# A change to a kernel

A Trainium2 kernel in Tile. Each change is traced through the code before it is run; then its result is given, and at the end why.

## The inputs

From the reference program:

~~~python
D_MODEL = 1024
BATCH = 1
SEQ = 1024
DEPTH = 1
D_CONV = D_MODEL
CONV_A_WIDTH = 3
EXPAND = 2
D_INNER = EXPAND * D_MODEL
HEAD_DIM = 64
N_HEADS = D_INNER // HEAD_DIM
N_GROUPS = 4
D_STATE = 128
SSD_CONV_WIDTH = 4
CHUNK = 128
D_XBC = D_INNER + 2 * N_GROUPS * D_STATE
D_FF = 2816
FFN_CONV_WIDTH = 3
N_IN = 2 * D_MODEL + 3 * D_CONV + D_INNER + D_XBC + N_HEADS
EPS = 1e-5
DT_MIN = 1e-3
DT_MAX = 1e-1
kernel_name = "hybrid_shortconv_ssd_gated_merge_convffn"
_drawn_inputs = setup_inputs
def setup_inputs(seed: int = 0) -> dict:
    key = jax.random.key(seed)
    ks = jax.random.split(key, 24)
    f32 = jnp.float32
    def nrm(k, shape, scale):
        return jax.random.normal(k, shape, f32) * scale
    dt0 = jnp.exp(jax.random.uniform(ks[9], (DEPTH, N_HEADS), f32)
                  * (np.log(DT_MAX) - np.log(DT_MIN)) + np.log(DT_MIN))
    dt_bias = dt0 + jnp.log(-jnp.expm1(-dt0))
    return {
        "x": nrm(ks[0], (BATCH, SEQ, D_MODEL), 1.0),
        "norm_mix_w": 1.0 + nrm(ks[1], (DEPTH, D_MODEL), 0.02),
        "w_in": nrm(ks[2], (DEPTH, D_MODEL, N_IN), D_MODEL ** -0.5),
        "conv_a_w": nrm(ks[3], (DEPTH, CONV_A_WIDTH, D_CONV), CONV_A_WIDTH ** -0.5),
        "w_a_out": nrm(ks[4], (DEPTH, D_CONV, D_MODEL), D_CONV ** -0.5),
        "ssd_conv_w": nrm(ks[5], (DEPTH, SSD_CONV_WIDTH, D_XBC), SSD_CONV_WIDTH ** -0.5),
        "ssd_conv_b": nrm(ks[6], (DEPTH, D_XBC), 0.02),
        "dt_bias": dt_bias,
        "a_log": jnp.log(jax.random.uniform(ks[7], (DEPTH, N_HEADS), f32, 1.0, 16.0)),
        "d_skip": 1.0 + nrm(ks[8], (DEPTH, N_HEADS), 0.02),
        "ssd_norm_w": 1.0 + nrm(ks[10], (DEPTH, D_INNER), 0.02),
        "w_s_out": nrm(ks[11], (DEPTH, D_INNER, D_MODEL), D_INNER ** -0.5),
        "w_o": nrm(ks[12], (DEPTH, D_MODEL, D_MODEL), D_MODEL ** -0.5),
        "norm_ffn_w": 1.0 + nrm(ks[13], (DEPTH, D_MODEL), 0.02),
        "w_up": nrm(ks[14], (DEPTH, D_MODEL, 2 * D_FF), D_MODEL ** -0.5),
        "ffn_conv_w": nrm(ks[15], (DEPTH, FFN_CONV_WIDTH, D_FF), FFN_CONV_WIDTH ** -0.5),
        "ffn_conv_b": nrm(ks[16], (DEPTH, D_FF), 0.02),
        "w_down": nrm(ks[17], (DEPTH, D_FF, D_MODEL), D_FF ** -0.5),
        "final_norm_w": 1.0 + nrm(ks[18], (D_MODEL,), 0.02),
    }
def setup_inputs(seed=0):
    import zlib
    import numpy as np
    out = dict(_drawn_inputs(seed))
    spreads = {}
    factors = {'ssd_conv_b': 4.161,
     'd_skip': 8.0,
     'ssd_norm_w': 5.981,
     'norm_ffn_w': 4.302,
     'ffn_conv_b': 6.617,
     'final_norm_w': 2.902}
    for name, (base, spread) in spreads.items():
        noise = np.random.default_rng([zlib.crc32(name.encode()), seed]).standard_normal(out[name].shape)
        drawn = base * np.exp(spread * noise) if base else spread * noise
        out[name] = __import__('jax').numpy.asarray(drawn.astype(out[name].dtype))
    for name, factor in factors.items():
        out[name] = (out[name] * factor).astype(out[name].dtype)
    return out
~~~

## The kernel

This version passes the check below. Parts that the changes do not touch are left out, as marked.

~~~python
from contextlib import ExitStack
import concourse.bass as bass
import concourse.tile as tile
from concourse import mybir
from concourse._compat import with_exitstack
from concourse.masks import make_identity
F32 = mybir.dt.float32
F32R = mybir.dt.float32r
AF = mybir.ActivationFunctionType
ALU = mybir.AluOpType
PSUM = bass.MemoryType.PSUM
DRAM = bass.MemoryType.DRAM
P = 128
SEQ = 1024
DM = 1024
HALF = 512
NK = DM // P
NG = 4
NH = 32
HG = NH // NG
HD = 64
DFF = 2816
NFF = DFF // P
KF = NFF // 2
NCH = SEQ // P
EPS = 1e-5
GA, GS, BA, CA, VA, ZZ, XB, BB, CB = 0, 8, 16, 24, 32, 40, 56, 72, 76
NIN = 80 * P
NRAW, NW, NBIG, NB4, NC2, NT2, NROW = 4, 13, 14, 3, 6, 1, 6
LO_DVE = ("t1", "b22")
NWAT = 1
BEFORE = (
    ("xb", 16), ("z", 0), ("xb", 20), ("xb", 0), ("z", 2), ("xb", 2),
)
BESIDE = (
# ... lines 36 to 41 left out
STAGES = LOAD_M, LOAD_IN, DECAY, TRANS, LOAD_Z, DIAG, SQUARES, NORM = -9, -9, -6, -4, -3, 0, 3, 6
AHEAD = 300
LATE, LATE4, FIN4 = 2, 4, 2
def f32(ap):
    return ap.bitcast(F32)
@with_exitstack
def tile_block(
# ... lines 49 to 51 left out
    norm_mix_w: bass.AP,
    w_in: bass.AP,
    w_dt: bass.AP,
    conv_a_w: bass.AP,
# ... lines 56 to 71 left out
):
    nc = tc.nc
    pe, dve, act, pool, sp = nc.tensor, nc.vector, nc.scalar, nc.gpsimd, nc.sync
    def mkpool(name, bufs, **kw):
        return ctx.enter_context(tc.tile_pool(name=name, bufs=bufs, **kw))
    cst = mkpool("cst", 1)
    wp = mkpool("wp", 1)
    big = mkpool("big", 1)
    scr = mkpool("scr", 1)
# ... lines 81 to 83 left out
    scm = mixer.enter_context(tc.tile_pool(name="scm", bufs=1))
    cur = {"b4": scm, "n": NB4}
    def big_tile(name, dt=F32, shape=(P, 4, HALF)):
        return big.tile(list(shape), dt, tag="big", name=name, bufs=NBIG)
    def s4(name):
        return scr.tile([P, SEQ + 4], F32, tag="s4", name=name, bufs=3)
    def b4(name, shape=(P, SEQ)):
        return cur["b4"].tile(list(shape), F32, tag="b4", name=name, bufs=cur["n"])
    def extra_tile(name, dt=F32, shape=(P, 4, HALF)):
        return cur["x"].tile(list(shape), dt, tag="x", name=name, bufs=4)
    def c2(name, dt=F32):
        return scr.tile([P, HALF], dt, tag="c2", name=name, bufs=NC2)
    def t2(name):
        return scr.tile([P, HALF], F32, tag="t2", name=name, bufs=NT2)
    def w2(name, dt=F32R):
        return wp.tile([P, HALF], dt, tag="w", name=name, bufs=NW)
    def row(name, w=2 * P):
        return cur["row"].tile([P, w], F32, tag="row", name=name, bufs=NROW)
    def tiny(name, w=1):
        return scr.tile([P, w], F32, tag="tiny", name=name, bufs=12)
    def mm_tile(name):
        return psm.tile([P, HALF], F32, tag="mm", name=name)
    def sd_tile(name):
        return psm.tile([P, HALF], F32, tag="sd", name=name)
    def const(shape, name, src=None):
        t = cst.tile(shape, F32, name=name)
        if src is not None:
            sp.dma_start(t, src)
        return t
    def split(v, hi, lo, eng=None):
        act.copy(hi, v)
        (eng or pool).tensor_tensor(lo, v, f32(hi), op=ALU.subtract)
    def wsplit(v, name, eng=None):
        hi, lo = w2(f"h_{name}"), w2(f"l_{name}")
        split(v, hi, lo, eng)
        return hi, lo
    def load(src, name, pool=None):
        raw = (pool or wp).tile([P, 1024], F32, tag="raw", name=f"raw_{name}", bufs=2 if pool else NRAW)
        sp.dma_start(raw, src)
        return raw
    halves = [slice(0, HALF), slice(HALF, SEQ)]
    ident = const([P, P], "ident")
    make_identity(nc, ident)
# ... lines 127 to 131 left out
    def rms_rows(src, wb, name, dst, junk=None):
        ss = tiny(f"ss_{name}")
        act.activation(dst if junk is None else junk, src, AF.Square, accum_out=ss)
        rs = tiny(f"rs_{name}")
        dve.tensor_scalar(rs, ss, 1.0 / DM, EPS, op0=ALU.mult, op1=ALU.add)
        r = tiny(f"r_{name}")
        pows.append(pool.tensor_tensor(r, rs, nhalf, op=ALU.pow))
        dve.scalar_tensor_tensor(dst, src, r, wb, op0=ALU.mult, op1=ALU.mult)
    def transposed(v, name, f=sd_tile):
        pts = []
        for q in range(2):
            pt = (sd_tile, f)[q](f"pt{q}_{name}")
            for k in range(4):
                kk = 4 * q + k
                pe.transpose(pt[:, k * P : (k + 1) * P], v[:, kk * P : (kk + 1) * P], ident)
            pts.append(pt.rearrange("p (k t) -> p k t", k=4))
        return pts
    COMBOS = ("a11", "a12", "a22", "s1", "s2", "s3", "s4")
    def operand(name, first=True):
        names = COMBOS[:2] if first else COMBOS[2:]
        return {
            c: (big_tile(f"{name}{c}h", F32R), big_tile(f"{name}{c}l", F32R)) for c in names
        }
    def fill_first(A, v, t, name):
        ts = slice(t * P, (t + 1) * P)
        for pt, c in zip(transposed(v, name), ("a11", "a12")):
            split(pt, A[c][0][:, :, ts], A[c][1][:, :, ts], dve)
    def fill_second(A, v, t, name, own=None):
        pts = transposed(v, f"{name}{t}", mm_tile)
        ts = slice(t * P, (t + 1) * P)
        def blocks(a):
            return a.rearrange("p (k t) -> p k t", k=4)
        def put(c, val, eng=dve):
            split(val, A[c][0][:, :, ts], A[c][1][:, :, ts], eng)
        def whole(c, o):
            hi, lo = (f32(a[:, :, ts]) for a in A[c])
            pool.tensor_tensor(o, hi, lo, op=ALU.add)
            return o
        s1, a21 = (blocks(v[:, h]) for h in halves)
        act.copy(s1, pts[1])
        dve.tensor_tensor(s1, s1, pts[0], op=ALU.add)
        put("s1", s1)
        act.copy(a21, pts[0])
        put("a22", pts[1])
        yield
        a11 = whole("a11", blocks(c2(f"a11{name}{t}")))
        dve.tensor_tensor(s1, s1, a11, op=ALU.subtract)
        put("s2", s1)
        dve.tensor_tensor(a21, a11, a21, op=ALU.subtract)
        put("s3", a21, pool)
        yield
        a12 = c2(f"a12{name}{t}") if own is None else own.tile(
            [P, HALF], F32, tag="own", name=f"own{name}{t}", bufs=4
        )
        a12 = whole("a12", blocks(a12))
        dve.tensor_tensor(a12, a12, s1, op=ALU.subtract)
        put("s4", a12)
        yield
    def in_turn(gens):
        for _ in range(3):
            for g in gens:
                next(g)
    def product(ps, c, w, start=True, stop=True, held=False):
        hi, lo = (t.rearrange("p (k c) -> p k c", k=4) for t in w)
        n = 0
        for wt, ct in ((hi, c[0]), (hi, c[1]), (lo, c[0])):
            for k in range(4):
                pe.matmul(
                    ps, wt[:, k, :], ct[:, k, :],
                    start=(start and n == 0), stop=(stop and n == 11), skip_group_check=held,
                )
                n += 1
    class Pair:
        def __init__(self, A, src1, src2, name, d1=None, d2=None, done=None, pool=None, r1=None):
            self.A, self.src2, self.name = A, src2, name
            self.d1, self.d2, self.done = d1, d2, done
            if r1 is None:
                r1 = load(src1, f"1{name}", pool)
            else:
                sp.dma_start(r1, src1)
            self.r1 = r1
            self.started, self.on_dve = False, LO_DVE
        def prod(self, c, v, nm, ps=None):
            name = self.name
            new = ps is None
            if new:
                ps = (sd_tile if nm == "b21" else mm_tile)(f"p{nm}{name}")
            eng = dve if nm in self.on_dve else pool
            product(ps, self.A[c], wsplit(v, f"{nm}{name}", eng), new, held=True)
            tick()
            return ps
        def first(self, late=False, hold=True, place=None):
            self.started = True
            p = self.prod("a11", self.r1[:, :HALF], "b11")
            d1 = None if self.d1 is None else self.d1[:, :HALF]
            if place is None:
                place = (d1 if hold else c2(f"m1{self.name}"), d1)
            self.m1, self.c11 = place
            act.copy(self.m1, p)
            self.hold, self.u = hold, p if hold else None
            p = self.prod("a12", self.r1[:, HALF:], "b21")
            dve.tensor_tensor(self.c11, self.m1, p, op=ALU.add)
            if not late:
                self.operands()
        def operands(self):
            name = self.name
            r1, r2 = self.r1, load(self.src2, f"2{name}")
            (b11, b21), (b12, b22) = ([r[:, h] for h in halves] for r in (r1, r2))
            self.t1, self.t2, self.t3, self.t4, self.b22 = b11, t2(f"t2{name}"), b12, b21, b22
            pool.tensor_tensor(self.t1, b12, b11, op=ALU.subtract)
            pool.tensor_tensor(self.t2, b22, self.t1, op=ALU.subtract)
            pool.tensor_tensor(self.t3, b22, b12, op=ALU.subtract)
            pool.tensor_tensor(self.t4, b21, self.t2, op=ALU.subtract)
        def so_far(self, o, c, w, nm):
            if self.hold:
                act.copy(o, self.prod(c, w, nm, self.u))
            else:
                dve.tensor_tensor(o, self.m1, self.prod(c, w, nm), op=ALU.add)
                self.m1 = o
        def s2(self):
            self.u2 = c2(f"u2{self.name}")
            self.so_far(self.u2, "s2", self.t2, "t2")
        def s1(self):
            self.v = self.prod("s1", self.t1, "t1")
        def s3(self):
            u3 = c2(f"u3{self.name}")
            self.so_far(u3, "s3", self.t3, "t3")
            dve.tensor_tensor(self.d2[:, HALF:], u3, self.v, op=ALU.add)
        def a22(self):
            self.so_far(self.d1[:, HALF:], "a22", self.t4, "t4")
        def s4(self):
            self.prod("s4", self.b22, "b22", self.v)
            dve.tensor_tensor(self.d2[:, :HALF], self.u2, self.v, op=ALU.add)
            self.done()
    last = [None]
    def then(p):
        q, last[0] = last[0], p
        if p is None:
            q.a22()
            q.s4()
        elif p.started:
            p.s1()
            if q is not None:
                q.a22()
            p.s2()
            if q is not None:
                q.s4()
            p.s3()
        else:
            p.first()
            q.a22()
            p.s2()
            q.s4()
            p.s1()
            p.s3()
    slots, clock = {}, [None]
    def tick():
        if clock[0] is not None:
            clock[0] += 1
            for f in slots.pop(clock[0], ()):
                f()
    xd_ = [dram.tile([P, 10, SEQ], F32, name=f"ssd_in{g}") for g in range(NG)]
    tad = dram.tile([P, NK, SEQ], F32, name="tad")
    gad = dram.tile([P, NK, SEQ], F32, name="gad")
    gsd = dram.tile([P, NK, SEQ], F32, name="gsd")
    mad = dram.tile([P, NK, SEQ], F32, name="mad")
    acd = dram.tile([2, P, P], F32, name="acd")
    yd, rd = {}, {}
    for g in range(NG):
        for hf in range(2):
            yd[g, hf] = dram.tile([P, 4, HALF], F32, name=f"yd{g}{hf}")
            rd[g, hf] = dram.tile([HALF], F32, name=f"rd{g}{hf}")
    ead = dram.tile([2, P, P], F32, name="ead")
    ced = dram.tile([P, 2], F32, name="ced")
    hd = dram.tile([NCH, P, DM], F32, name="hd")
    gd = dram.tile([NFF, P, SEQ], F32, name="gd")
    s3d = dram.tile([KF, P, HALF], F32, name="s3d")
    s21d = dram.tile([KF, P, SEQ], F32, name="s21d")
    s4d = dram.tile([KF, P, HALF], F32, name="s4d")
    td = dram.tile([KF, 4, P, HALF], F32, name="td")
    QT = 2 * P
    zeros = const([P, 4], "zeros")
    dve.memset(zeros, 0.0)
    nw = s4("nw_mix")[:, :DM]
    xs = []
    for t in range(0, NCH, 2):
        xt = big_tile(f"x{t}", shape=(P, 2, DM))
        for i in range(2):
            sp.dma_start(xt[:, i, :], x[(t + i) * P : (t + i + 1) * P, :])
            xs.append(xt[:, i, :])
            if t + i == NWAT:
                sp.dma_start(nw, norm_mix_w.unsqueeze(0).to_broadcast([P, DM]))
    U = operand("u")
    def u_norm(t):
        rms_rows(xs[t], nw, f"x{t}", xs[t], s4(f"sq{t}")[:, :DM])
    for t in range(4):
        u_norm(t)
        fill_first(U, xs[t], t, f"u{t}")
    rows_ = ExitStack()
    tk = scm.tile([P, 3, 2, 4, NH], F32, name="tk")
    cdb = scm.tile([P, 4, NH, 2], F32, name="cdb")
    tri = scm.tile([P, P], F32, name="tri")
    pool.memset(tri, 1.0)
    pool.affine_select(
        out=tri, in_=tri, compare_op=ALU.is_ge, fill=0.0, base=0,
        pattern=[[1, P]], channel_multiplier=-1,
    )
    cur["row"] = rows_.enter_context(tc.tile_pool(name="rowp", bufs=1))
    dt_ps = sd_tile("ps_dt")[:, :QT]
    dt_n = 0
    def dt_weights(v, nm):
        res = []
        for k in range(0, 4, 2):
            hi, lo = (
                w2(f"wdt{nm}{k}{s}")[:, : 2 * 224].rearrange("p (k c) -> p k c", k=2)
                for s in "hl"
# ... lines 348 to 352 left out
            split(v[:, k : k + 2, :], hi[:, :, 96:128], lo[:, :, 96:128], dve)
            res.append((hi, lo))
        return res
    def dt_add(w, c, qs):
        nonlocal dt_n
        for q in qs:
            ts = slice((q % 2) * QT, (q % 2 + 1) * QT)
            for wi, ci in ((0, 0), (0, 1), (1, 0)):
                for k in range(4):
                    pe.matmul(
                        dt_ps, w[k // 2][wi][:, k % 2, 96 - 32 * q : 224 - 32 * q],
                        U[c][ci][:, k, ts], start=(dt_n == 0), stop=(dt_n == 95),
                    )
                    dt_n += 1
    wdt = row("wdt").rearrange("p (k c) -> p k c", k=NK)
    sp.dma_start(wdt, w_dt)
    dt1 = dt_weights(wdt[:, :4, :], "1")
    dt_add(dt1, "a11", (0, 1))
    dt2 = dt_weights(wdt[:, 4:, :], "2")
    dt_add(dt2, "a12", (0, 1))
    wdf = row("wdf").rearrange("p (k c) -> p k c", k=NK)[:, :4, :]
    pool.tensor_tensor(wdf, wdt[:, 4:, :], wdt[:, :4, :], op=ALU.subtract)
    head, fills = [], []
    U.update(operand("u", False))
    for t in range(4, 8):
        u_norm(t)
    for j in range(4):
        t = 4 + j
        fills.append(fill_second(U, xs[t], j, "u", cur["row"]))
        next(fills[j])
        if j == 3:
            continue
        late = {} if j == 2 else {"pool": cur["row"]}
        d1 = s4("gt4")[:, :SEQ] if j == 2 else b4(f"gt{2 * j}")
        p = Pair(U, w_in[GA + 2 * j], w_in[GA + 2 * j + 1], f"g{GA + 2 * j}", d1, **late)
        p.first(True, False)
        head.append(p)
    for p in head[:2]:
        p.operands()
    for _ in range(2):
        for f in fills:
            next(f)
    scw = const([P, 24, 4], "scw", ssd_conv_w)
    scb = const([P, 24], "scb", ssd_conv_b)
    dtb = const([P, 1], "dtb", dt_bias)
    nega = const([P, 1], "nega", a_log)
    act.activation(nega, nega, AF.Exp)
    dve.tensor_scalar(nega, nega, -1.0, None, op0=ALU.mult)
    caw = const([P, NK, 3], "caw", conv_a_w)
    fcw = const([P, NFF, 3], "fcw", ffn_conv_w)
    fcb = const([P, NFF], "fcb", ffn_conv_b)
    dsk = const([P, NH // 2], "dsk", d_skip)
    wns = const([P, NH // 2], "wns", ssd_norm_w)
    ones = const([P, P], "ones")
    dve.memset(ones, 1.0)
    def decays(ps):
        zt = row("zt")
        dve.tensor_scalar(zt, ps, dtb, None, op0=ALU.add)
        ee = row("ee")
        act.activation(ee, zt, AF.Abs)
        act.activation(ee, ee, AF.Exp, scale=-1.0)
        s1 = row("s1")
        dve.tensor_scalar(s1, ee, 2.0, None, op0=ALU.add)
        dve.reciprocal(s1, s1)
        dve.tensor_tensor(s1, ee, s1, op=ALU.mult)
        s2 = ee
        dve.tensor_tensor(s2, s1, s1, op=ALU.mult)
        pp = row("pp")
        dve.tensor_scalar(pp, s2, 1.0 / 15, None, op0=ALU.mult)
        for k in (13, 11, 9, 7, 5, 3):
            dve.scalar_tensor_tensor(pp, pp, 1.0 / k, s2, op0=ALU.add, op1=ALU.mult)
        dve.scalar_tensor_tensor(pp, pp, 1.0, s1, op0=ALU.add, op1=ALU.mult)
        dve.tensor_scalar(zt, zt, 0.0, None, op0=ALU.max)
        dtv = s1
        dve.scalar_tensor_tensor(dtv, pp, 2.0, zt, op0=ALU.mult, op1=ALU.add)
        la = zt
# ... lines 429 to 439 left out
        ac3 = ac.rearrange("h (c l) -> h c l", c=2)
        ea = row("ea")
        act.activation(ea, ac, AF.Exp)
        for c in range(2):
            sp.dma_start(ead[c], ea[:, c * P : (c + 1) * P])
        dd = la
        dve.tensor_tensor(
            dd.rearrange("h (c l) -> h c l", c=2),
            ac3[:, :, P - 1 : P].to_broadcast([P, 2, P]), ac3, op=ALU.subtract,
        )
        act.activation(dd, dd, AF.Exp)
# ... lines 451 to 459 left out
        for b, arrs in enumerate(((ac, dtv), (dd,))):
            w = len(arrs) * QT
            pt = sd_tile(f"tkp{b}")[:, :w]
            for a, arr in enumerate(arrs):
                for c in range(2):
                    o = (2 * a + c) * P
                    pe.transpose(pt[:, o : o + P], arr[:, c * P : (c + 1) * P], ident)
            act.copy(tkf[:, b * HALF : b * HALF + w], pt)
    def ssd_slot(t):
        return (t // 4, t % 4) if t < 16 else ((t - 16) % 4, 4 + (t - 16) // 4)
    def taps(cv, ci, w, b):
        n = w.shape[1]
        act.activation(
            cv, ci[:, n - 1 : n - 1 + SEQ], AF.Identity, scale=w[:, n - 1 : n], bias=b
        )
        for j in range(n - 1):
            dve.scalar_tensor_tensor(
                cv, ci[:, j : j + SEQ], w[:, j : j + 1], cv, op0=ALU.mult, op1=ALU.add
            )
    def conv4(ci, t):
        cv = b4(f"cv{t}")
        taps(cv, ci, scw[:, t, :], scb[:, t : t + 1])
        act.activation(cv, cv, AF.Silu)
        g, slot = ssd_slot(t)
        act.dma_start(xd_[g][:, slot, :], cv)
    def xbc_pair(t):
        cis = [s4(f"xbc{t + i}") for i in range(2)]
        for ci in cis:
            pool.memset(ci[:, 0:3], 0.0)
        d = [ci[:, 3 : 3 + SEQ] for ci in cis]
        def done():
            for i in range(2):
                conv4(cis[i], t + i)
        then(Pair(U, w_in[XB + t], w_in[XB + t + 1], f"xb{t}", *d, done))
    def z_pair(t):
        zs = [b4(f"z{t + i}") for i in range(2)]
        def done():
            for i, z in enumerate(zs):
                act.activation(z, z, AF.Silu)
                act.dma_start(xd_[(t + i) // 4][:, 6 + (t + i) % 4, :], z)
        then(Pair(U, w_in[ZZ + t], w_in[ZZ + t + 1], f"z{t}", *zs, done))
    taken = {}
    def ca_pair(i):
        cc = b4(f"cc{i}")
        pr = s4(f"pr{i}")
        pool.memset(pr[:, 0:2], 0.0)
        pv = pr[:, 2 : 2 + SEQ]
        def done():
            dve.tensor_tensor(pv, pv, cc, op=ALU.mult)
            dve.tensor_scalar(cc, pv, caw[:, i, 2:3], None, op0=ALU.mult)
            for j in range(2):
                dve.scalar_tensor_tensor(
                    cc, pr[:, j : j + SEQ], caw[:, i, j : j + 1], cc, op0=ALU.mult, op1=ALU.add
                )
            taken[i] = cc
        then(Pair(U, w_in[CA + i], w_in[VA + i], f"cv{i}", cc, pv, done))
    def ba_pair(i0):
        bs = [s4(f"ba{i0 + i}")[:, :SEQ] for i in range(2)]
        def done():
            for i in range(2):
                cc = taken.pop(i0 + i)
                dve.tensor_tensor(cc, cc, bs[i], op=ALU.mult)
                sp.dma_start(tad[:, i0 + i, :], cc)
        then(Pair(U, w_in[BA + i0], w_in[BA + i0 + 1], f"ba{i0}", *bs, done))
    def gate_pair(b, dst, j):
        gt = [b4(f"gt{b + j + i}") for i in range(2)]
        then(Pair(
            U, w_in[b + j], w_in[b + j + 1], f"g{b + j}", *gt, lambda: gates_done(gt, dst, j)
        ))
    def gates_done(gts, dst, j):
        for i, gt in enumerate(gts):
            act.activation(gt, gt, AF.Tanh, scale=0.5)
            act.dma_start(dst[:, j + i, :], gt)
    for i, p in enumerate(head):
        if i == 2:
            p.operands()
        p.d2 = b4(f"gt{2 * i + 1}")
        p.done = lambda p=p, i=i: gates_done((p.d1, p.d2), gad, 2 * i)
        then(p)
    dt_add(dt1, "s1", (2, 3))
    dt3 = dt_weights(wdf, "3")
    dt_add(dt3, "a22", (2, 3))
    decays(dt_ps)
    rows_.close()
    ssp = mixer.enter_context(tc.tile_pool(name="ssp", bufs=1))
    def heads(t):
        return t.rearrange("p (h d) -> p h d", h=HG)
    def tiles(t):
        return t.rearrange("p (j l) -> p j l", j=4)
    states, decayed, stats = {}, {}, {}
    def ssd_chunk(s):
        g, c = divmod(s, NCH)
        nm = f"{g}_{c}"
# ... lines 553 to 557 left out
        m = ssp.tile([P, HG, P], F32, tag="m", name=f"m{nm}", bufs=2)
        act.dma_start(m, acd[cc, hq].unsqueeze(0).to_broadcast([P, HG, P]))
        yield
        inp = ssp.tile([P, 6, P], F32, tag="in", name=f"in{nm}", bufs=2)
# ... lines 562 to 589 left out
        bk = ssp.tile([P, P], F32, tag="bk", name=f"bk{nm}", bufs=1)
        act.copy(bk, pb)
        cb = ssp.tile([P, P], F32, tag="cb", name=f"cb{nm}", bufs=1)
# ... lines 593 to 602 left out
        zt = ssp.tile([P, 4, P], F32, tag="z", name=f"zt{nm}", bufs=2)
# ... lines 604 to 623 left out
        dve.tensor_tensor(xt, xt, tiles(pd), op=ALU.add)
# ... lines 625 to 627 left out
        if c < NCH - 1:
            if st is None:
                st = states[g] = ssp.tile([P, HALF], F32, tag="st", name=f"st{g}", bufs=1)
# ... lines 631 to 633 left out
        if c < NCH - 2:
            q1, c1 = (c + 1) // 2, (c + 1) % 2
            decayed[g] = sn = ssp.tile([P, HALF], F32, tag="sn", name=f"sn{nm}", bufs=1)
# ... lines 637 to 646 left out
        sums = ssp.tile([P, P], F32, tag="ss", name=f"ss{nm}", bufs=1)
# ... lines 648 to 657 left out
        if c % 4 == 3:
            pr = sd_tile(f"pr{nm}")[:4, :P]
            pe.transpose(pr, r, ident)
            rr = ssp.tile([P, P], F32, tag="ss", name=f"rr{nm}", bufs=1)
# ... lines 662 to 664 left out
    def at(n, f):
        slots.setdefault(n, []).append(f)
    NS = NG * NCH
# ... lines 668 to 672 left out
    def run(kind, i):
        if kind == "xb":
            xbc_pair(i)
        elif kind == "z":
            z_pair(i)
        elif kind == "ca":
            ca_pair(i)
        elif kind == "ba":
            ba_pair(i)
        else:
            gate_pair(*((GA, gad) if kind == "ga" else (GS, gsd)), i)
# ... lines 684 to 694 left out
    def sub(o, p, q, eng=dve):
        eng.tensor_tensor(o, p, q, op=ALU.subtract)
    def add(o, p, q, eng=dve):
        eng.tensor_tensor(o, p, q, op=ALU.add)
    def w_sums(k):
        r, r2 = (s4(f"wd{f}{k}")[:, :SEQ] for f in range(2))
        for f, t in enumerate((r, r2)):
            sp.dma_start(t, w_down[f * KF + k])
        b11, b12 = (r[:, h] for h in halves)
        b21, b22 = (r2[:, h] for h in halves)
        sub(b11, b12, b11)
        sub(b12, b22, b12, pool)
        sub(b22, b22, b11)
        sub(b21, b22, b21, pool)
        for i, t in enumerate((b11, b22, b12, b21)):
            sp.dma_start(td[k, i], t)
    def ta_half(hf, res):
        for q in range(2):
            new = extra_tile if hf and q else big_tile
            hi, lo = new(f"tah{hf}{q}", F32R), new(f"tal{hf}{q}", F32R)
            res.append((hi, lo))
            tt = (extra_tile if hf else big_tile)(f"ta{hf}{q}")
            for k in range(0, 4, 2):
                ks = slice(k, k + 2)
                sp.dma_start(tt[:, ks, :], tad[:, 4 * q + k : 4 * q + k + 2, halves[hf]])
                split(tt[:, ks, :], hi[:, ks, :], lo[:, ks, :], dve)
                yield
    def y_a(hf, ta, beside):
        sl = halves[hf]
        for j in range(NK):
            raw = load(w_a_out[j], f"wa{hf}{j}")
            ps = mm_tile(f"ya{hf}{j}")
            for q in range(2):
                w = wsplit(raw[:, halves[q]], f"wa{hf}{j}{q}", pool if q else dve)
                product(ps, ta[q], w, start=q == 0, stop=q == 1)
            gh = c2(f"ga{hf}{j}")
            sp.dma_start(gh, gad[:, j, sl])
            dve.scalar_tensor_tensor(gh, gh, 1.0, ps, op0=ALU.add, op1=ALU.mult)
            sp.dma_start(mad[:, j, sl], gh)
            beside(j)
    def y_half(hf, res):
        for g in range(NG):
            rb = c2(f"rb{hf}{g}")
            sp.dma_start(
                rb,
                rd[g, hf].unsqueeze(0).to_broadcast([P, HALF]),
            )
            hi, lo = big_tile(f"yh{hf}{g}", F32R), big_tile(f"yl{hf}{g}", F32R)
            res.append((hi, lo))
            yt = (extra_tile if hf else big_tile)(f"y{hf}{g}")
            sp.dma_start(yt, yd[g, hf])
            for j in range(0, 4, 2):
# ... lines 747 to 752 left out
                split(raw, hi[:, j : j + 2, :], lo[:, j : j + 2, :], dve)
                yield
    def s_out(hf, ys, beside):
        sl = halves[hf]
        mg = []
        for q in range(2):
            new = extra_tile if hf and q else big_tile
            mg.append((new(f"mh{hf}{q}", F32R), new(f"ml{hf}{q}", F32R)))
        for j in range(NK):
            ps = mm_tile(f"so{hf}{j}")
            for kk in range(2):
                raw = load(w_s_out[kk * NK + j], f"ws{hf}{j}{kk}")
                for i in range(2):
                    g = 2 * kk + i
                    w = wsplit(raw[:, halves[i]], f"ws{hf}{j}{g}", pool if i else dve)
                    product(ps, ys[g], w, start=g == 0, stop=g == NG - 1)
            gs, ma = c2(f"gs{hf}{j}"), c2(f"ma{hf}{j}")
            sp.dma_start(gs, gsd[:, j, sl])
            sp.dma_start(ma, mad[:, j, sl])
# ... lines 772 to 777 left out
    hs = {}
    nwf = s4("nw_ffn")[:, :DM]
    sp.dma_start(nwf, norm_ffn_w.unsqueeze(0).to_broadcast([P, DM]))
    def out_proj(mg, t0, nt, parts=(0, 1)):
        for n in parts:
            ns = slice(n * HALF, (n + 1) * HALF)
            pss = [(sd_tile if n == 1 and nt == 4 else mm_tile)(f"wo{n}{t0 + t}") for t in range(nt)]
            for kp in range(4):
                raw = load(w_o[4 * n + kp], f"wo{n}{t0}{kp}")
                ws = [
                    wsplit(
                        raw[:, i * HALF : (i + 1) * HALF], f"wo{n}{t0}{kp}{i}",
                        dve if i == 1 else pool,
                    )
                    for i in range(2)
                ]
                for t in range(nt):
                    tt = (t0 + t) % 4
                    ts = slice(tt * P, (tt + 1) * P)
                    for i in range(2):
                        k = 2 * kp + i
                        mh, ml = (a[:, k % 4, ts] for a in mg[k // 4])
                        wh, wl = ws[i]
                        pe.matmul(pss[t], mh, wh, start=k == 0, stop=False)
                        pe.matmul(pss[t], mh, wl, start=False, stop=False)
                        pe.matmul(pss[t], ml, wh, start=False, stop=k == NK - 1)
            for t in range(nt):
                ht = hs[t0 + t][:, ns]
                dve.scalar_tensor_tensor(ht, pss[t], 0.5, ht, op0=ALU.mult, op1=ALU.add)
    def load_x(hf):
        for tp in range(2):
            t0 = 4 * hf + 2 * tp
            ht = extra_tile(f"h{t0}", shape=(P, 2, DM))
            sp.dma_start(ht, x[t0 * P : (t0 + 2) * P, :].rearrange("(t p) c -> p t c", t=2))
            hs[t0], hs[t0 + 1] = ht[:, 0, :], ht[:, 1, :]
    def v_norm(t):
        v = hs[t]
        sp.dma_start(hd[t], v)
        ss = [tiny(f"vs{t}{n}") for n in range(2)]
        for n in range(2):
            act.activation(c2(f"vq{t}{n}"), v[:, halves[n]], AF.Square, accum_out=ss[n])
        rs = tiny(f"rs_v{t}")
        add(rs, ss[0], ss[1])
        dve.tensor_scalar(rs, rs, 1.0 / DM, EPS, op0=ALU.mult, op1=ALU.add)
        r = tiny(f"r_v{t}")
        pows.append(pool.tensor_tensor(r, rs, nhalf, op=ALU.pow))
        dve.scalar_tensor_tensor(v, v, r, nwf, op0=ALU.mult, op1=ALU.mult)
        return v
    def all_sums():
        for k in range(KF):
            w_sums(k)
            yield
    def beside(*gens):
        return lambda j: [next(g, None) for g in gens]
    sums = all_sums()
    ta0, ta1, ys0, ys1 = [], [], [], []
    for _ in ta_half(0, ta0):
        pass
    yh = y_half(0, ys0)
    y_a(0, ta0, beside(yh, yh))
    mg0 = s_out(0, ys0, beside(ta_half(1, ta1), sums))
    yh = y_half(1, ys1)
    y_a(1, ta1, beside(yh, yh, sums))
    load_x(0)
    out_proj(mg0, 0, 4)
    def fill_beside(j):
        if j % 2 == 0:
            fill_first(V, v_norm(j // 2), j // 2, f"v{j // 2}")
    V = operand("v")
    mg = s_out(1, ys1, fill_beside)
    load_x(1)
    V.update(operand("v", False))
    def v_second(t):
        v = v_norm(t)
        return fill_second(V, v, t - 4, "v")
    out_proj(mg, 4, 2)
    out_proj(mg, 6, 2, (0,))
    in_turn([v_second(t) for t in (4, 5)])
    out_proj(mg, 6, 2, (1,))
    EARLY = 4
    cis, ffn = {}, {}
    def ci_tile(i):
        cis[i] = ci = s4(f"fci{i}")
        pool.memset(ci[:, 0:2], 0.0)
        return ci[:, 2 : 2 + SEQ]
    def ffn_pair(i):
        place, kw = None, {}
        if 2 <= i < EARLY:
            xt = extra_tile(f"fx{i}")
            kw["r1"] = xt[:, 0:2, :].rearrange("p k t -> p (k t)")
            place = (xt[:, 2, :], xt[:, 3, :])
        else:
            kw["d1"] = ci_tile(i)
        ffn[i] = p = Pair(V, w_up[i], w_up[NFF + i], f"up{i}", **kw)
        if i < EARLY:
            p.on_dve = LO_DVE + ("b11", "b21")
            p.first(True, False, place)
    def ffn_place(i):
        p = ffn[i]
        if p.d1 is None:
            p.d1 = ci_tile(i)
            act.copy(p.d1[:, :HALF], p.c11)
        if i < EARLY:
            with tc.issue_after(pows[-1].ins):
                p.operands()
    vs = [v_second(t) for t in (6, 7)]
    for i in range(EARLY):
        ffn_pair(i)
        if i == 1:
            for g in vs:
                next(g)
    for _ in range(2):
        for g in vs:
            next(g)
    scf = mkpool("scf", 1)
    two = {}
    def side(name, src):
        t = scf.tile([P, SEQ], F32, tag="side", name=name, bufs=2)
        sp.dma_start(t, src)
        return t
    def g_sums(i, cv, free):
        a, b = (cv[:, h] for h in halves)
        if i < KF:
            s3 = free[:, :HALF]
            sub(s3, a, b)
            sp.dma_start(s3d[i], s3)
            return
        k = i - KF
        gk = side(f"gk{k}", gd[k])
        s2, s1 = (gk[:, h] for h in halves)
        add(s1, s1, b)
        sub(s2, s1, s2)
        sp.dma_start(s21d[k], gk)
        s4t = free[:, :HALF]
        sub(s4t, a, s2, pool)
        sp.dma_start(s4d[k], s4t)
    def ffn_done(i):
        ci, h3 = cis.pop(i), ffn.pop(i).d2
        cv = two.pop(i)
        taps(cv, ci, fcw[:, i, :], fcb[:, i : i + 1])
        act.activation(cv, cv, AF.Silu)
        dve.tensor_tensor(cv, cv, h3, op=ALU.mult)
        sp.dma_start(gd[i], cv)
        g_sums(i, cv, h3)
    for i in range(NFF):
        if i >= EARLY:
            ffn_pair(i)
        ffn_place(i)
        both = extra_tile(f"h3{i}", shape=(P, 2, SEQ))
        ffn[i].d2, two[i] = both[:, 0, :], both[:, 1, :]
        ffn[i].done = lambda i=i: ffn_done(i)
        then(ffn[i])
    then(None)
    nwo = s4("nw_out")[:, :DM]
    sp.dma_start(nwo, final_norm_w.unsqueeze(0).to_broadcast([P, DM]))
    def mms(ps, t, k, aa, bb):
        ts = slice(t * P, (t + 1) * P)
        pe.matmul(ps, aa[0][:, ts], bb[0], start=k == 0, stop=False)
        pe.matmul(ps, aa[0][:, ts], bb[1], start=False, stop=False)
        pe.matmul(ps, aa[1][:, ts], bb[0], start=False, stop=k == KF - 1)
    def operands(name, srcs):
        n = 2 * len(srcs)
        hi = big_tile(f"{name}h", F32R, (P, n, HALF))
        lo = big_tile(f"{name}l", F32R, (P, n, HALF))
        for j, pr in enumerate(srcs):
            raw = wp.tile([P, 2, HALF], F32, tag="raw", name=f"{name}r{j}", bufs=NRAW)
            for x in range(2):
                sp.dma_start(raw[:, x, :], pr[x])
            js = slice(2 * j, 2 * j + 2)
            act.copy(hi[:, js, :], raw)
            if j == 0:
                sub(lo[:, js, :], raw, f32(hi[:, js, :]))
            else:
                for x, eng in ((0, dve), (1, pool)):
                    sub(lo[:, 2 * j + x, :], raw[:, x, :], f32(hi[:, 2 * j + x, :]), eng)
        return [
            tuple((hi[:, j + x, :], lo[:, j + x, :]) for x in range(2)) for j in range(0, n, 2)
        ]
    def sweep(name, srcs, nprod, late, done, ahead, beside=None):
        banks = [
            [f(f"{name}{i}{t}") for i, f in zip(range(nprod), (mm_tile, sd_tile))]
            for t in range(4)
        ]
        held = []
        for k in range(KF):
            with tc.high_priority(offset=ahead):
                ops = operands(f"{name}{k}", srcs(k))
            if k < KF - late:
                for t in range(4):
                    for i in range(nprod):
                        mms(banks[t][i], t, k, *ops[i])
            else:
                held.append((k, ops))
            if beside is not None:
                beside(k)
        for t in range(4):
# ... lines 974 to 977 left out
    def rows_pair(t0):
        rt = big_tile(f"r{t0}", shape=(P, 2, DM))
        sp.dma_start(rt, hd[t0 : t0 + 2].rearrange("t p c -> p t c"))
        return [rt[:, 0, :], rt[:, 1, :]]
    sums = {}
    def norm_part(t, n, o):
        sums[t, n] = ss = tiny(f"os{t}{n}")
        act.activation(o, rows[t][:, halves[n]], AF.Square, accum_out=ss)
    def finish(t, o):
        norm_part(t, 1, o)
        rs = tiny(f"ors{t}")
        add(rs, sums[t, 0], sums[t, 1])
        dve.tensor_scalar(rs, rs, 1.0 / DM, EPS, op0=ALU.mult, op1=ALU.add)
        r = tiny(f"or{t}")
        pool.tensor_tensor(r, rs, nhalf, op=ALU.pow)
        return r
    def wd(f, k, n):
        return w_down[f * KF + k][:, halves[n]]
    def ga(f, k, h):
        return gd[f * KF + k][:, halves[h]]
    rows = []
    def srcs1(k):
        return (ga(0, k, 0), wd(0, k, 0)), (s3d[k], td[k, 2])
    def done1(t, q1, q7):
        if t == 0:
            for t0 in range(0, NCH, 2):
                rows.extend(rows_pair(t0))
        m = c2(f"dm1{t}")
        act.copy(m, q1)
        for cs in halves:
            add(rows[t][:, cs], rows[t][:, cs], q1)
        add(m, m, q7)
        for cs in halves:
            add(rows[4 + t][:, cs], rows[4 + t][:, cs], m, pool)
    sweep("d1", srcs1, 2, LATE, done1, AHEAD)
    def srcs2(k):
        return (s21d[k][:, halves[0]], td[k, 1]), (s21d[k][:, halves[1]], td[k, 0])
    def done2(t, q6, q5):
        m, o = c2(f"dm2{t}"), rows[4 + t]
        act.copy(m, q6)
        add(o[:, :HALF], o[:, :HALF], q6)
        add(m, m, q5)
        for oo in (rows[t][:, HALF:], o[:, HALF:]):
            add(oo, oo, m, pool)
    sweep("d2", srcs2, 2, LATE, done2, AHEAD)
    def srcs3(k):
        return (ga(1, k, 1), td[k, 3]), (ga(1, k, 0), wd(1, k, 0))
    def done3(t, q4, q2):
        o, o1 = rows[4 + t], rows[t][:, :HALF]
        sub(o[:, :HALF], o[:, :HALF], q4)
        add(o1, o1, q2)
        norm_part(t, 0, q2)
        pool.tensor_tensor(o1, o1, nwo[:, :HALF], op=ALU.mult)
    sweep("d3", srcs3, 2, LATE, done3, AHEAD)
    def srcs4(k):
        return ((s4d[k], wd(1, k, 1)),)
    def finish_second(k):
        t = k - FIN4
        if 0 <= t < 4:
            norm_part(4 + t, 0, c2(f"sq0{t}"))
            r, o = finish(4 + t, c2(f"sq1{t}")), rows[4 + t]
            dve.scalar_tensor_tensor(o, o, r, nwo, op0=ALU.mult, op1=ALU.mult)
            sp.dma_start(out[(4 + t) * P : (5 + t) * P, :], o)
    def done4(t, q3):
        o1, o2 = (rows[t][:, cs] for cs in halves)
        add(o2, o2, q3)
        r = finish(t, q3)
        act.activation(o1, o1, AF.Copy, scale=r)
        dve.scalar_tensor_tensor(o2, o2, r, nwo[:, HALF:], op0=ALU.mult, op1=ALU.mult)
        for cs in halves:
            sp.dma_start(out[t * P : (t + 1) * P, cs], rows[t][:, cs])
    sweep("d4", srcs4, 1, LATE4, done4, AHEAD, beside=finish_second)
def layout(inputs):
    import numpy as np
    def cols(w, kk, n):
        k, m = w.shape
        w = w.reshape(k // (P * kk), kk, P, m // n, n)
        return np.ascontiguousarray(w.transpose(0, 3, 2, 1, 4)).reshape(-1, P, kk * n)
    a = {k: np.asarray(v) for k, v in inputs.items()}
    w_in = a["w_in"][0]
    def chan(w):
        return np.ascontiguousarray(w.reshape(w.shape[0], -1, P).transpose(2, 1, 0))
    return {
        "x": a["x"][0],
        "norm_mix_w": a["norm_mix_w"][0],
        "w_in": cols(w_in[:, :NIN], NK, P),
        "w_dt": cols(w_in[:, NIN:], NK, NH).reshape(P, NK, NH),
        "conv_a_w": chan(a["conv_a_w"][0]),
        "w_a_out": cols(a["w_a_out"][0], NK, P),
        "ssd_conv_w": chan(a["ssd_conv_w"][0]),
        "ssd_conv_b": chan(a["ssd_conv_b"])[:, :, 0],
        "dt_bias": np.tile(a["dt_bias"][0], 4)[:, None],
        "a_log": np.tile(a["a_log"][0], 4)[:, None],
# ... lines 1071 to 1081 left out
def kernel(**inputs):
# ... lines 1083 to 1089 left out
    for name, a in layout(inputs).items():
        a = np.ascontiguousarray(a)
        arrays[f"in_{name}"] = a
        args.append(
            nc.dram_tensor(f"in_{name}", a.shape, mybir.dt.from_np(a.dtype), kind="ExternalInput").ap()
        )
    args.append(nc.dram_tensor("out_0", (SEQ, DM), F32, kind="ExternalOutput").ap())
# ... lines 1097 to 1101 left out
~~~

## The check

Each version is built for the chip and then run in the instruction-level simulator with its race detector on. The run must end, and the outputs must be finite and agree with the reference within bounds. A version can fail by a data race, a semaphore race, a deadlock, NaN or inf, wrong values, a read of memory that it has not written, or a refusal by the build. The simulator fills memory that was never written with NaN and refuses most reads of bytes that still belong to an earlier tile. Tile gives a tile its slot at its first write; tiles of one tag take their slots in the order in which the code first writes them, while other ready work may be reordered; a deadlock over slots is found when the kernel is built. The race detector takes semaphore waits and drains, with what follows from them, as order. Queue order serves between TensorE's matmuls and transposes, except in the row-tile case below; on another engine it does not order a compute instruction's write after an earlier compute instruction's read, whatever the distance. It also counts as data races, when nothing orders them, two engines on one PSUM bank and 32-partition quadrant, reads included; two matmuls from different row tiles of one tiling mode into one bank and quadrant; and two Pool instructions in which different Q7 cores both read or both write the same 16 partitions, the cores being counted from each operand's start partition. A wait on an engine's compute instruction covers its earlier compute instructions. Most reads of SBUF or PSUM bytes last written under another tensor's name are refused, padding included.

## Change 1, to the kernel above

~~~diff
--- before.py
+++ after.py
@@ -152,19 +152,24 @@
         return {
             c: (big_tile(f"{name}{c}h", F32R), big_tile(f"{name}{c}l", F32R)) for c in names
         }
-    def fill_first(A, v, t, name):
+    def blocks(a):
+        return a.rearrange("p (k t) -> p k t", k=4)
+    def fill_first(A, v, t, name, keep=False):
         ts = slice(t * P, (t + 1) * P)
-        for pt, c in zip(transposed(v, name), ("a11", "a12")):
+        for pt, c, h in zip(transposed(v, name), ("a11", "a12"), halves):
             split(pt, A[c][0][:, :, ts], A[c][1][:, :, ts], dve)
-    def fill_second(A, v, t, name, own=None):
+            if keep:
+                act.copy(blocks(v[:, h]), pt)
+    def fill_second(A, v, t, name, first=None, own=None):
         pts = transposed(v, f"{name}{t}", mm_tile)
         ts = slice(t * P, (t + 1) * P)
-        def blocks(a):
-            return a.rearrange("p (k t) -> p k t", k=4)
         def put(c, val, eng=dve):
             split(val, A[c][0][:, :, ts], A[c][1][:, :, ts], eng)
-        def whole(c, o):
+        def whole(c, nm):
+            if first is not None:
+                return blocks(first[:, halves[c == "a12"]])
             hi, lo = (f32(a[:, :, ts]) for a in A[c])
+            o = blocks(c2(f"{nm}{name}{t}"))
             pool.tensor_tensor(o, hi, lo, op=ALU.add)
             return o
         s1, a21 = (blocks(v[:, h]) for h in halves)
@@ -174,23 +179,26 @@
         act.copy(a21, pts[0])
         put("a22", pts[1])
         yield
-        a11 = whole("a11", blocks(c2(f"a11{name}{t}")))
+        a11 = whole("a11", "a11")
         dve.tensor_tensor(s1, s1, a11, op=ALU.subtract)
         put("s2", s1)
         dve.tensor_tensor(a21, a11, a21, op=ALU.subtract)
-        put("s3", a21, pool)
+        if first is None:
+            put("s3", a21, pool)
+            yield
+        a12 = whole("a12", "a12")
+        s4 = a12 if own is None else blocks(
+            own.tile([P, HALF], F32, tag="own", name=f"own{name}{t}", bufs=4)
+        )
+        dve.tensor_tensor(s4, a12, s1, op=ALU.subtract)
+        if first is not None:
+            yield
+            put("s3", a21, pool)
+        put("s4", s4)
         yield
-        a12 = c2(f"a12{name}{t}") if own is None else own.tile(
-            [P, HALF], F32, tag="own", name=f"own{name}{t}", bufs=4
-        )
-        a12 = whole("a12", blocks(a12))
-        dve.tensor_tensor(a12, a12, s1, op=ALU.subtract)
-        put("s4", a12)
-        yield
-    def in_turn(gens):
-        for _ in range(3):
-            for g in gens:
-                next(g)
+    def stage(gens):
+        for g in gens:
+            next(g)
     def product(ps, c, w, start=True, stop=True, held=False):
         hi, lo = (t.rearrange("p (k c) -> p k c", k=4) for t in w)
         n = 0
@@ -210,7 +218,7 @@
             else:
                 sp.dma_start(r1, src1)
             self.r1 = r1
-            self.started, self.on_dve = False, LO_DVE
+            self.started, self.begun, self.on_dve = False, False, LO_DVE
         def prod(self, c, v, nm, ps=None):
             name = self.name
             new = ps is None
@@ -257,8 +265,16 @@
             u3 = c2(f"u3{self.name}")
             self.so_far(u3, "s3", self.t3, "t3")
             dve.tensor_tensor(self.d2[:, HALF:], u3, self.v, op=ALU.add)
+            if self.begun:
+                c21 = self.d1[:, HALF:]
+                dve.tensor_tensor(c21, c21, u3, op=ALU.add)
+        def early(self):
+            self.s1()
+            act.copy(self.d1[:, HALF:], self.prod("a22", self.t4, "t4"))
+            self.begun = True
         def a22(self):
-            self.so_far(self.d1[:, HALF:], "a22", self.t4, "t4")
+            if not self.begun:
+                self.so_far(self.d1[:, HALF:], "a22", self.t4, "t4")
         def s4(self):
             self.prod("s4", self.b22, "b22", self.v)
             dve.tensor_tensor(self.d2[:, :HALF], self.u2, self.v, op=ALU.add)
@@ -270,7 +286,8 @@
             q.a22()
             q.s4()
         elif p.started:
-            p.s1()
+            if not p.begun:
+                p.s1()
             if q is not None:
                 q.a22()
             p.s2()
@@ -326,7 +343,7 @@
         rms_rows(xs[t], nw, f"x{t}", xs[t], s4(f"sq{t}")[:, :DM])
     for t in range(4):
         u_norm(t)
-        fill_first(U, xs[t], t, f"u{t}")
+        fill_first(U, xs[t], t, f"u{t}", True)
     rows_ = ExitStack()
     tk = scm.tile([P, 3, 2, 4, NH], F32, name="tk")
     cdb = scm.tile([P, 4, NH, 2], F32, name="cdb")
@@ -376,22 +393,21 @@
     U.update(operand("u", False))
     for t in range(4, 8):
         u_norm(t)
-    for j in range(4):
-        t = 4 + j
-        fills.append(fill_second(U, xs[t], j, "u", cur["row"]))
-        next(fills[j])
-        if j == 3:
-            continue
-        late = {} if j == 2 else {"pool": cur["row"]}
-        d1 = s4("gt4")[:, :SEQ] if j == 2 else b4(f"gt{2 * j}")
-        p = Pair(U, w_in[GA + 2 * j], w_in[GA + 2 * j + 1], f"g{GA + 2 * j}", d1, **late)
+    for t in range(4, 8):
+        fills.append(fill_second(U, xs[t], t - 4, "u", xs[t - 4], cur["row"]))
+    stage(fills)
+    for j in range(0, 6, 2):
+        late = {} if j == 4 else {"pool": cur["row"]}
+        d1 = s4("gt4")[:, :SEQ] if j == 4 else b4(f"gt{j}")
+        p = Pair(U, w_in[GA + j], w_in[GA + j + 1], f"g{GA + j}", d1, **late)
         p.first(True, False)
         head.append(p)
     for p in head[:2]:
         p.operands()
-    for _ in range(2):
-        for f in fills:
-            next(f)
+    for p in head[:2]:
+        p.early()
+    stage(fills)
+    stage(fills)
     scw = const([P, 24, 4], "scw", ssd_conv_w)
     scb = const([P, 24], "scb", ssd_conv_b)
     dtb = const([P, 1], "dtb", dt_bias)
@@ -852,7 +868,8 @@
         return fill_second(V, v, t - 4, "v")
     out_proj(mg, 4, 2)
     out_proj(mg, 6, 2, (0,))
-    in_turn([v_second(t) for t in (4, 5)])
+    vs = [v_second(t) for t in (4, 5)]
+    stage(vs)
     out_proj(mg, 6, 2, (1,))
     EARLY = 4
     cis, ffn = {}, {}
@@ -880,15 +897,19 @@
         if i < EARLY:
             with tc.issue_after(pows[-1].ins):
                 p.operands()
-    vs = [v_second(t) for t in (6, 7)]
+    vn = [v_second(t) for t in (6, 7)]
     for i in range(EARLY):
         ffn_pair(i)
         if i == 1:
-            for g in vs:
-                next(g)
-    for _ in range(2):
-        for g in vs:
-            next(g)
+            stage(vn)
+    for i in range(2):
+        ffn_place(i)
+    for g in vs, vn:
+        stage(g)
+    for i in range(2):
+        ffn[i].early()
+    for g in vs, vn:
+        stage(g)
     scf = mkpool("scf", 1)
     two = {}
     def side(name, src):
@@ -922,7 +943,8 @@
     for i in range(NFF):
         if i >= EARLY:
             ffn_pair(i)
-        ffn_place(i)
+        if i >= 2:
+            ffn_place(i)
         both = extra_tile(f"h3{i}", shape=(P, 2, SEQ))
         ffn[i].d2, two[i] = both[:, 0, :], both[:, 1, :]
         ffn[i].done = lambda i=i: ffn_done(i)
~~~

### Trace

1. The hunks in order.
- `blocks` moves out. `fill_first(..., keep)` adds an ACT copy of each PSUM transpose into the two halves of `v`.
- `fill_second` gains `first`. `whole` may return a view of `first`. The s3 put moves past a yield when `first` is given. `in_turn` becomes `stage`.
- `Pair` gains `begun` and `early()`, which runs products s1 and a22 ahead. `s3` adds `u3` into `d1[:, HALF:]`, and `a22` is skipped when begun. These touch tags `w`, `mm` and `c2`.
- `then` skips `s1` for begun pairs.
- Mix phase: `keep=True`; all four fills do stage 1 first; then three `first()` calls, two `operands()`, two `early()`, and stages 2 and 3.
- FFN phase: tokens 4 and 5 do only stage 1 before the last `out_proj`. `ffn_place(0)` and `ffn_place(1)` move ahead, followed by stage 2, `early()` for pairs 0 and 1, and stage 3. The loop places only `i >= 2`.

2. Does `keep` overwrite `v` before it is transposed? `zip(transposed(v, name), ...)` evaluates the whole call first, so all eight transposes are recorded before either copy. The copy is [128, 4, 128] fp32 from PSUM by ACT, which is legal. `xs[t-4]` pairs with column block `t-4`, and `halves[c == "a12"]` indexes 0 for a11 and 1 for a12. The values agree: s2 = s1 - a11, s3 = a11 - a21, s4 = a12 - s2.

3. Does tag `big` (14 slots) still fit?
- x0, x2, x4, x6 and the four a11/a12 tiles make 8. s1, a22 and s2 (h and l) make 14.
- s3h and s3l need x0 and x2. Their last readers are the stage 2 subtractions `dve.tensor_tensor(s4, a12, s1, ...)` of j = 0..3, which write `own` (4 buffers) and need no big slot.
- s4h and s4l need x4 and x6, whose last readers are the four `put("s3", a21, pool)`. Those write s3 tiles that already have slots. The put for j=1 follows s4h's first write in the code, but does not depend on it and can go ahead.
This tag closes.

4. Is the algebra of `early` right? Before: u2 = m1 + s2·t2, u3 = u2 + s3·t3, c21 = u3 + a22·t4. Now `d1[:, HALF:]` holds a22·t4 and `c21 + u3` is added in `s3`, before `done()` in `s4`. Same sum. Products s1 and a22 need only U["s1"] and U["a22"], complete after the first `stage(fills)`.

5. PSUM: each `early` keeps `self.v` in an `mm` tile. Pairs 0 and 1 hold two; `s2` and `s3` use further ones briefly; `s4` of pair 0 frees its `v` during `then(head[1])`. The `psm` pool line is left out, but `sweep` opens four `mm` and four `sd` tiles at once, so at least four `mm` buffers exist. No shortage is seen.

6. What do the two `early()` calls require of `operands()`? `self.t2` is `t2(f"t2{name}")`, tag `t2`, with `bufs=NT2`, and the constants give NT2 = 1. By hand for head pairs 0 and 1:
- `operands()` of pair 0 writes t2_0 = b22 - t1 in the only slot. It is read by `t4 = b21 - t2` and, later, by the weight split in `s2()`.
- `operands()` of pair 1 records the write of t2_1. It needs the slot, so it needs the last reader of t2_0: `split` inside `self.so_far(self.u2, "s2", self.t2, "t2")` of pair 0, reached only in `then(head[0])`.
Before the change, this wait was harmless. After both `operands()` came fills, and `then(head[0])` ran s1 and s2 of pair 0 with nothing of pair 1's t4 in front. Work behind the blocked write could be taken ahead.

7. Does the new code place anything dependent on t2_1 in front of that split, on an ordered resource? `w2` tiles have tag `w`, and first writes of one tag follow code order. The order in tag `w` is now:
- early of pair 0: h/l t1_0, h/l t4_0;
- early of pair 1: h/l t1_1, h/l t4_1;
- then(head[0]): h/l t2_0.
`early` does `self.prod("a22", self.t4, "t4")`, so h_t4_1 is first written by `act.copy(hi, v)` with v = t4_1. t4_1 is produced by `pool.tensor_tensor(self.t4, b21, self.t2, ...)` of pair 1, which reads t2_1.

8. Follow the cycle. h_t4_1 waits for t4_1; t4_1 waits for t2_1; t2_1 waits for the release of t2_0; that release waits for both reads of t2_0 in pair 0's `s2` split; that split writes h_t2_0 and l_t2_0, which cannot be first written before h_t4_1 and l_t4_1. The cycle closes. Could 13 `w` buffers avoid it? The order of first writes within the tag holds whatever the number of free slots. Tag `mm` repeats it: pt4 of pair 1 comes before pt2 of pair 0.

9. Could pair 0's t2 be released by its t4 use alone? No: `then(head[0])` still calls `p.s2()` for a begun pair, and only `s1` is skipped there. Does the diff change NT2 or `t2`? No hunk touches either.

10. FFN: `for i in range(2): ffn_place(i)` calls `operands()` for pairs 0 and 1, then `ffn[i].early()` for both, and `s2` of pair 0 comes only in `then(ffn[0])`. It is the same cycle with t2up0 and t2up1. The former loop placed pair 1 only after `then(ffn[0])`.

11. Remaining places, briefly. `extra` slots: h30 needs h4's, free after stage 3 of tokens 4 and 5, which precedes the loop. V's big tiles total 14, and the last ones wait for mg's two, released by the last `out_proj`, independent of V. Each generator yields three times and gets three `stage` calls. The local name `s4` in `fill_second` hides no use of the function there.

12. Weighing: values, big slots and PSUM hold. The single `t2` slot, needed by pair 1's t4 ahead of pair 0's `s2`, makes a circular wait on every schedule that keeps the order of first writes in tag `w`. It arises from slots, so it should be found when the kernel is built, before anything runs. The forecast is a deadlock.

Verdict before the run: it deadlocks (chance of passing: 6 in 100).

### Result

The version deadlocked.

~~~text
DeadlockException: Deadlock detected!
Tile raw_1xb16_998 (needed by I-999, InstDMACopy from kernel.py::122) is waiting for a slot of tag 'raw' of pool 'wp' (bufs=4); all of that tag's slots are held by raw_1g4_509, raw_2g0_548, raw_2g2_555, raw_2g4_797.
Tile t2g2_557 (needed by I-559, InstTensorTensor from kernel.py::250) is waiting for a slot of tag 't2' of pool 'scr' (bufs=1); all of that tag's slots are held by t2g0_550.
Tile xbc20_1285 (needed by I-1287, InstMemset from kernel.py::504) is waiting for a slot of tag 's4' of pool 'scr' (bufs=3); all of that tag's slots are held by gt4_508, xbc16_994, xbc17_995.
If the tiles on a line above must be live at the same time, raise bufs= for their tag or give some of them another tag.
  line 1119, in kernel: with tile.TileContext(nc, schedule_with_timeline_sim=True) as tc:
~~~

## Trying a fix

Steps 6 to 8 found this fault, and step 10 its FFN twin: `t2g2_557` waits on the one `t2` slot that `t2g0_550` holds. The `raw` and `s4` waits follow. Both `early()` calls need two slots; one `w` buffer, equally large, pays for it.

~~~diff
--- before.py
+++ after.py
@@ -27,5 +27,5 @@
 GA, GS, BA, CA, VA, ZZ, XB, BB, CB = 0, 8, 16, 24, 32, 40, 56, 72, 76
 NIN = 80 * P
-NRAW, NW, NBIG, NB4, NC2, NT2, NROW = 4, 13, 14, 3, 6, 1, 6
+NRAW, NW, NBIG, NB4, NC2, NT2, NROW = 4, 12, 14, 3, 6, 2, 6
 LO_DVE = ("t1", "b22")
 NWAT = 1
~~~

With two slots, t2 of pair 1 is written before pair 0's `s2`; the third `operands()` follows that `s2` in both phases. Each `w` and `t2` tile takes 2 KiB per partition, so the total stays the same. The printed peak in `w` is eight dt tiles plus a product's two, within 12. The `big` tag is absent from the message. FFN order and the unprinted `psm` line remain the risks, both moderate. Chance of passing: 82 in 100.

The patched version passed the check.

The run confirms that a second `t2` slot breaks the circular wait with both `early()` calls kept in each phase, and that 12 `w` buffers are enough; it was not run on a chip. The patch cures the fault for the check. It gives up one buffer of split weights. The FFN twin was never seen to fail alone, and no run shows whether SBUF had room for both sizes.

## Why change 1 failed

Steps 6 to 8 have the cycle. The rule that decides it is the check's own: tiles of one tag are first written in code order. The message does not name tag `w`; that link follows from this rule, and the second `t2` slot removes the wait at its other end. The tag `mm` is no part of the cycle: the first pair's t2 is released by the split that reads it, and the product behind that split reads `w` tiles.

Before the change the slot was just as single, but every product on the second head pair's t4 came after the first pair's `s2()`.

On a chip. The build stops while the instructions are being ordered, so no program exists and nothing reaches a chip.

The trace in hindsight. The forecast of a deadlock was right, and steps 6 to 8 decided it. One remark in step 8 is false: tag `mm` does not repeat the cycle. The matmuls of the first pair's t2 product read h_t2_0 and l_t2_0, not t2_0, so their wait for an `mm` tile does not delay the release of t2_0. Step 5 inferred at least four `mm` buffers because the `psm` line is left out; the patched version, which keeps both `v` tiles, supports that there are enough. Its pass also bears out, within the check, steps 3 and 4 on the `big` slots and the split sum. The FFN cycle of step 10 was not run alone; the patched version keeps that order of products and passes with two `t2` slots.

To carry over. When products are moved ahead of another pair's turn, follow each operand back to its tag's buffer count: if it needs a slot whose last reader comes later, check whether the moved work takes tiles of a shared tag before that reader does.
